# A change to a kernel

A Trainium2 kernel in raw Bass for eight cores. Each change is traced through the code before it is run; then its result is given, and at the end why.

## The inputs

From the reference program:

~~~python
D_MODEL = 1024
BATCH = 8
SEQ = 4096
DEPTH = 1
CHUNK = 64
Q_BLOCK = 128
MIX_WIDTH = D_MODEL
GLA_WIDTH = MIX_WIDTH // 2
DSA_WIDTH = MIX_WIDTH - GLA_WIDTH
GLA_HEADS = 4
GLA_DV = GLA_WIDTH // GLA_HEADS
GLA_DK = GLA_DV // 2
GLA_QK = GLA_HEADS * GLA_DK
GLA_LOWRANK = 16
GLA_TAU = 16.0
DSA_HEADS = 8
DSA_DH = DSA_WIDTH // DSA_HEADS
IDX_HEADS = 8
IDX_DIM = 64
TOPK_MAX = 256
D_FF = 2816
LN_EPS = 1e-5
RMS_EPS = 1e-6
DEEPNORM_ALPHA = (2.0 * DEPTH) ** 0.25
DEEPNORM_BETA = (8.0 * DEPTH) ** -0.25
IN_SPLITS = (GLA_QK, GLA_QK, GLA_WIDTH, GLA_WIDTH, GLA_LOWRANK,
             DSA_WIDTH, DSA_WIDTH, DSA_WIDTH, IDX_HEADS * IDX_DIM, IDX_DIM, IDX_HEADS)
IN_TOTAL = 2 * GLA_QK + 2 * GLA_WIDTH + GLA_LOWRANK + 3 * DSA_WIDTH + IDX_HEADS * IDX_DIM + IDX_DIM + IDX_HEADS
def setup_inputs(seed: int = 0) -> dict:
    key = jax.random.key(seed)
    ks = jax.random.split(key, 17)
    nrm = lambda k, shape, fan_in, gain=1.0: jax.random.normal(k, shape, jnp.float32) * (gain * fan_in ** -0.5)
    return {
        "x": jax.random.normal(ks[0], (BATCH, SEQ, D_MODEL), jnp.float32),
        "w_in": nrm(ks[1], (DEPTH, D_MODEL, IN_TOTAL), D_MODEL),
        "w_gla_a2": nrm(ks[2], (DEPTH, GLA_LOWRANK, GLA_QK), GLA_LOWRANK),
        "b_gla_a": 0.1 * jax.random.normal(ks[3], (DEPTH, GLA_QK), jnp.float32),
        "gla_norm_g": 1.0 + 0.02 * jax.random.normal(ks[4], (DEPTH, GLA_DV), jnp.float32),
        "w_out": nrm(ks[5], (DEPTH, MIX_WIDTH, D_MODEL), MIX_WIDTH, DEEPNORM_BETA),
        "ffn1_w_gu": nrm(ks[6], (DEPTH, D_MODEL, 2 * D_FF), D_MODEL),
        "ffn1_w_down": nrm(ks[7], (DEPTH, D_FF, D_MODEL), D_FF, DEEPNORM_BETA),
        "ffn2_w_gu": nrm(ks[8], (DEPTH, D_MODEL, 2 * D_FF), D_MODEL),
        "ffn2_w_down": nrm(ks[9], (DEPTH, D_FF, D_MODEL), D_FF, DEEPNORM_BETA),
        "ln1_g": 1.0 + 0.02 * jax.random.normal(ks[10], (DEPTH, D_MODEL), jnp.float32),
        "ln1_b": 0.02 * jax.random.normal(ks[11], (DEPTH, D_MODEL), jnp.float32),
        "ln2_g": 1.0 + 0.02 * jax.random.normal(ks[12], (DEPTH, D_MODEL), jnp.float32),
        "ln2_b": 0.02 * jax.random.normal(ks[13], (DEPTH, D_MODEL), jnp.float32),
        "ln3_g": 1.0 + 0.02 * jax.random.normal(ks[14], (DEPTH, D_MODEL), jnp.float32),
        "ln3_b": 0.02 * jax.random.normal(ks[15], (DEPTH, D_MODEL), jnp.float32),
    }
~~~

## The kernel

This version passes the check below. Parts that the changes do not touch are left out, as marked.

~~~python
from contextlib import ExitStack
import numpy as np
import concourse.bass as bass
import concourse.mybir as mybir
from concourse.alu_op_type import AluOpType as ALU
from concourse.bass_utils import run_bass_kernel_spmd
F32 = mybir.dt.float32
BF16 = mybir.dt.bfloat16
AF = mybir.ActivationFunctionType
AX = mybir.AxisListType
D = 1024
DFF = 2816
NFC = 22
SEQ = 4096
NCORES = 8
STK = 512
ALPHA = 2.0 ** 0.25
C_FFN = 0.25 / ALPHA
C_MIX = 1.0 / ALPHA
# ... lines 20 to 28 left out
O_G1, O_D1, O_PJ, O_WO, O_G2, O_D2 = 0, 22, 34, 50, 54, 76
# ... lines 30 to 43 left out
FILLS = [("ik", 7, 1, 0), ("iq0", 1, 1, 0), ("iq1", 2, 0, 1), ("iq2", 0, 1, 0), ("iq3", 7, 0, 1), ("iw", 1, 0, 1),
         ("dq0", 2, 1, 0), ("dq1", 0, 1, 0), ("dq2", 7, 1, 0), ("dq3", 1, 1, 0), ("wt", 2, 0, 1),
         ("dk0", 0, 1, 0), ("dk1", 7, 1, 0), ("dk2", 1, 1, 0), ("dk3", 2, 1, 0),
         ("gq0", 0, 0, 1), ("gq1", 7, 0, 1), ("gk0", 1, 0, 1), ("gk1", 2, 0, 1)]
FILLS += [("gv%d" % t, (0, 7, 1, 2)[t], 1, 0) for t in range(4)]
FILLS += [("kt0", 0, 1, 0), ("kt1", 7, 0, 1)]
# ... lines 50 to 52 left out
CA = [sum(f[2] for f in FILLS[:n + 1]) for n in range(len(FILLS))]
CV = [sum(f[3] for f in FILLS[:n + 1]) for n in range(len(FILLS))]
TA, TV = CA[-1], CV[-1]
CHUNK_OF = {"ga": 0, "ik": 0, "iq": 1, "iw": 3, "dq": 4, "dk": 6, "gq": 8, "gk": 9, "gv": 10, "gg": 12, "dv": 14}
CHUNK_END = ["ik", "iq1", "iq3", "iw", "dq1", "dq3", "dk1", "dk3", "gq1", "gk1", None, "gv3", None, "gg3", None, "dv3"]
def build(T):
    NST = T // STK
# ... lines 60 to 78 left out
    res = sb("res", [128, 4, D], F32)
# ... lines 80 to 87 left out
    gb = sb("gb", [128, 2, D], F32)
# ... lines 89 to 110 left out
    th = [gub[:, 0:512], gub[:, 512:1024]]
# ... lines 112 to 132 left out
    lnvr, lnrs, lnnm = sm(56, 60), sm(60, 64), sm(64, 68)
# ... lines 134 to 138 left out
    psum = es.enter_context(nc.psum_tensor("ps", [128, 4096], F32))
    ps = [psum[:, i * 512:(i + 1) * 512] for i in range(8)]
# ... lines 141 to 155 left out
    a_xT, a_th, a_uc, a_nrm = sem("a_xT"), sem("a_th"), sem("a_uc"), sem("a_nrm")
    a_pj, a_gg, a_gaT, a_dln, a_dE = sem("a_pj"), sem("a_gg"), sem("a_gaT"), sem("a_dln"), sem("a_dE")
# ... lines 158 to 163 left out
    v_sg, v_mask, v_om, v_wo = sem("v_sg"), sem("v_mask"), sem("v_om"), sem("v_wo")
    l_init, l_v, l_ln, l_g, l_gs, l_aT, l_rs, l_gp = (sem("l_init"), sem("l_v"), sem("l_ln"), sem("l_g"), sem("l_gs"), sem("l_aT"),
                                                 sem("l_rs"), sem("l_gp"))
    block = es.enter_context(nc.Block())
    SLOTS = range(-1, NST + 1)
    def has_dsa(s):
        return 0 <= s < NST
    def ffns(s):
        return ([(s - 1, 1)] if s >= 1 else []) + ([(s + 1, 0)] if s + 1 < NST else [])
    FNO, LNO, TRO, LDO, STO = {}, {}, {}, {}, {}
    for s_ in SLOTS:
        if s_ >= 1:
            LNO[s_ - 1, 1] = len(LNO)
            TRO["y", s_ - 1] = len(TRO)
            LDO["h", s_ - 1] = len(LDO)
        for s2, k_ in ffns(s_):
            if k_ == 0:
                TRO["x", s2] = len(TRO)
                LDO["x", s2] = len(LDO)
            FNO[s2, k_] = len(FNO)
            LNO[s2, 2 * k_] = len(LNO)
            if k_ == 0:
                TRO["h", s2] = len(TRO)
    for s_ in SLOTS:
        for s2, k_ in ffns(s_):
            STO["o" if k_ else "h", s2] = len(STO)
    def rows(d, s):
        return d[s * STK:(s + 1) * STK, :].rearrange("(a p) d -> a p d", p=128)
    def n_rel(qb):
        return sum(8 * (q // 4 + 1) for q in range(qb))
    def n_kt(qb):
        return sum(q // 4 + 1 for q in range(qb))
    def n_kb(qb):
        return sum(q + 1 for q in range(qb))
    def n_vp(qb):
        return sum(q // 2 + 1 for q in range(qb))
# ... lines 200 to 213 stand in the diff
        for t in range(-1, 4):
            q = min(left, quota[t + 1] if t < 3 else left)
            if t == 2:
                q = max(0, left - last)
            qb = 4 * s + t
            main = [("y", t, 0, 0)] if t < 0 and s else []
            if t < 3:
                main += [("sel", t + 1, b, 7) for b in range(2 * (s + 1) + 1)]
            if t < 0:
                main += [("gA", t, 0, 10), ("gI", t, 0, 10)] + [("gO", t, i, 6) for i in range(4)] + [("gT", t, 0, 0)]
            else:
                main += [("att", t, u, 5) for u in range(qb + 1)] + [("pv", t, 0, 4)]
            want = sum(m[3] for m in main)
            f = min(1.0, q / want) if t < 3 else 1.0
            done = 0.0
            for kind, tt, i, n in main:
                k = min(int(done + n * f) - int(done), q)
                done += n * f
# ... lines 232 to 237 stand in the diff
                q -= k
                left -= k
            if t >= 0:
                us.append(("om", t, 0, 0))
        while left > 0:
            k = min(8, left)
            us.append(("tail", 4, 0, k))
            left -= k
        return us
    def events(s):
        ev, at = [], 0
        for n, (s2, k) in enumerate(ffns(s)):
            if k == 0:
                ev += [(at + c + 1, "xT", (s2, k), c) for c in range(8)]
                at += MM_XT
            ev += [(at + 16 * fc + 8, "th", (s2, k), fc) for fc in range(NFC)]
            ev += [(at + 16 * fc + 16, "uc", (s2, k), fc) for fc in range(NFC)]
            if k == 1 and len(ffns(s)) > 1:
                ev.append((at + 16 * NFC + 16, "xs", ffns(s)[1], 0))
            for dh in range(2):
# ... lines 258 to 272 stand in the diff
        return out
# ... lines 274 to 282 stand in the diff
            for o in range(34):
                first = 16 * o if o < O_D1 else 352 + (o - O_D1) // 6 * 88 + (o - O_D1) % 6 * 16
                todo.append((at_ + first, ("f", FNO[s2, k_], o, (O_G2 if k_ else O_G1) + o)))
            at_ += MM_FFN
        at_ = 0
        for kind_, t_, u_, n_ in units(s_):
            u_ = u_ - 1 if kind_ == "att" else 4 * s_ + t_
            if kind_ in ("att", "pv") and u_ >= 0 and u_ % 2 == 0:
                LOADS.append(("v", 4 * s_ + t_, u_ // 2, None))
            at_ += n_
            while todo and todo[0][0] < at_:
                LOADS.append(todo.pop(0)[1])
        LOADS += [w_ for _, w_ in todo]
    W = [w_ for w_ in LOADS if w_[0] != "v"]
    FIRST = {}
    for w_ in W:
        FIRST.setdefault(w_[3], len(FIRST))
    CAST = sorted(FIRST, key=lambda c: FIRST[c])
    WPOS = {w_[:3]: j_ for j_, w_ in enumerate(W)}
    VORD = [w_[1:3] for w_ in LOADS if w_[0] == "v"]
    def fill_wait(e, s, n):
        if FILLS[n][2]:
# ... lines 305 to 310 stand in the diff
                return m
        return None
    def chunk_read(e, j):
        kind, n, o, _c = W[j]
        if kind == "f" and o < O_D1:
            e.wait_ge(p_u, n * NFC + o + 1)
        elif kind == "f":
            d = o - O_D1
            if d % 6 == 5:
                e.wait_ge(p_dn, 8 * n + 4 * (d // 6) + 4)
# ... lines 321 to 330 left out
    def _(pe):
# ... lines 332 to 336 left out
        def turned(kind, s):
            tr = TRO[kind, s]
            if kind == "x":
                pe.wait_ge(d_xs, 16 * (s + 1))
            else:
                pe.wait_ge(a_nrm, 4 * (LNO[s, 0 if kind == "h" else 1] + 1))
            for c in range(8):
                if c >= 4:
                    pe.wait_ge(v_xT if c % 2 else a_xT, 4 * tr + (c - 4) // 2 + 1)
                for t4 in range(4):
                    o = ps[c % 4][:, t4 * 128:(t4 + 1) * 128]
                    if kind == "x":
                        ins = pe.matmul(o, xs[:, t4, c * 128:(c + 1) * 128], identb[:], start=t4 == 0, stop=t4 == 3)
                    else:
                        ins = pe.transpose(o, res[:, t4, c * 128:(c + 1) * 128], identf)
                ins.then_inc(p_tr, 1)
                yield
        def ffn(s, k):
            n = FNO[s, k]
            xT = xTs[s % 2]
# ... lines 357 to 359 left out
            for fc in range(NFC):
                f = n * NFC + fc
                wv = weights("f", n, fc).rearrange("p (c f) -> p c f", c=8)
# ... lines 363 to 365 left out
                for c in range(8):
                    ins = pe.matmul(ps[bg], wv[:, c, 0:128], xT[:, c, :], start=c == 0, stop=c == 7)
# ... lines 368 to 372 left out
                for c in range(8):
                    ins = pe.matmul(ps[bu], wv[:, c, 128:256], xT[:, c, :], start=c == 0, stop=c == 7)
# ... lines 375 to 379 left out
            for dh in range(2):
                for g in range(6):
                    wv = weights("f", n, O_D1 + 6 * dh + g).rearrange("p (i f) -> p i f", i=4)
                    for i in range(min(4, NFC - 4 * g)):
# ... lines 384 to 386 left out
                        for t4 in range(4):
                            if dh == 1 and fc == 0:
                                pe.wait_ge(v_res, 8 * n + t4 + 1)
                            ins = pe.matmul(ps[t4], aT[:, fc, t4 * 128:(t4 + 1) * 128], wv[:, i, :],
# ... lines 391 to 396 left out
        def stream(s):
            for s2, k in ffns(s):
                if k == 0:
                    if s2 >= 2:
                        pe.wait_ge(v_res, 8 * FNO[s2 - 2, 1] + 8)
                    yield from turned("x", s2)
                yield from ffn(s2, k)
        def projection(s):
            xT = xTs[s % 2]
# ... lines 406 to 411 left out
            wv = weights("p", s, 0).rearrange("p (c f) -> p c f", c=8)
            for c in range(8):
                ins = pe.matmul(ps[0], wv[:, c, 0:128], xT[:, c, :], start=c == 0, stop=c == 7)
            ins.then_inc(p_ga, 1)
            for n in range(len(FILLS)):
# ... lines 417 to 427 left out
                elif kind == "kt":
                    fill_wait(pe, s, FIX["gk1"])
# ... lines 430 to 435 left out
                elif kind == "iw":
                    wv = weights("p", s, CHUNK_OF[kind]).rearrange("p (c f) -> p c f", c=8)
                    for t4 in range(4):
                        for c in range(8):
                            ins = pe.matmul(ps[bank][:, t4 * 8:t4 * 8 + 8], xT[:, c, t4 * 128:(t4 + 1) * 128],
                                            wv[:, c, 0:8], start=t4 == 0 and c == 0, stop=t4 == 3 and c == 7)
                elif kind in ("gv", "gg", "dv"):
                    if name[2] != "0":
                        continue
                    for i in range(2):
                        wv = weights("p", s, CHUNK_OF[kind] + i).rearrange("p (c f) -> p c f", c=8)
                        for t4 in range(4):
# ... lines 448 to 451 left out
                            for c in range(8):
                                ins = pe.matmul(ps[b4][:, i * 256:(i + 1) * 256], xT[:, c, t4 * 128:(t4 + 1) * 128],
                                                wv[:, c, :], start=i == 0 and c == 0, stop=i == 1 and c == 7)
# ... lines 455 to 459 left out
                else:
                    p = int(name[2]) if len(name) > 2 else 1
                    wv = weights("p", s, CHUNK_OF[kind] + p // 2).rearrange("p (c f) -> p c f", c=8)
                    for c in range(8):
                        ins = pe.matmul(ps[bank], wv[:, c, p % 2 * 128:(p % 2 + 1) * 128], xT[:, c, :],
                                        start=c == 0, stop=c == 7)
                ins.then_inc(p_pj, 1)
                if name == "ik":
                    pe.wait_ge(a_gaT, s + 1)
                    for t4 in range(4):
# ... lines 470 to 475 stand in the diff
                        for t4 in range(4):
                            ins = pe.matmul(ps[5 + p][:, t4 * 128:(t4 + 1) * 128], spt[:, t4, p * 128:(p + 1) * 128],
                                            trin, start=t4 == 0, stop=t4 == 3)
                    ins.then_inc(p_dec, 1)
            for n in range(len(FILLS) - 4, len(FILLS)):
                fill_wait(pe, s, n)
            pe.wait_ge(a_dE, s + 1)
        def gla(s, kind, i):
            if kind == "gA":
                pe.wait_ge(a_acc, n_kt(4 * s + 1))
            for t4 in range(4) if kind != "gO" else (i,):
                gi = 4 * s + t4
                tsl = slice(t4 * 128, (t4 + 1) * 128)
                if kind == "gA":
# ... lines 490 to 493 left out
                elif kind == "gI":
# ... lines 495 to 499 left out
                elif kind == "gO":
# ... lines 501 to 517 left out
        def select(s, t4, b):
            qb = 4 * s + t4
            N = (qb + 1) * 128
            nb = 2 * (s + 1)
# ... lines 522 to 531 left out
            if b < nb:
# ... lines 533 to 590 left out
            qb = 4 * s + t4
            pe.wait_ge(v_om, qb + 1)
            for i in range(4):
                ins = pe.matmul(ps[4][:, i * 128:(i + 1) * 128], omx[:, i * 128:(i + 1) * 128], identb[:],
                                start=i == 0, stop=i == 3)
            ins.then_inc(p_om, 1)
        def wout(s):
            xT = xTs[s % 2]
            pe.wait_ge(a_gT, 4 * s + 4)
            pe.wait_ge(a_omT, 4 * s + 4)
# ... lines 601 to 614 stand in the diff
        pe.wait_ge(d_cf, 16)
        pe.wait_ge(v_id, 1)
# ... lines 617 to 625 stand in the diff
                elif kind == "att":
                    attend(s, t, i)
                elif kind == "pv":
                    pv(s, t, 4 * s + t)
                elif kind == "om":
                    om(s, t)
# ... lines 632 to 646 stand in the diff
            tr = TRO[kind, s]
            act.wait_ge(p_tr, 8 * tr + c + 1)
            dst = xTs[s % 2][:, c, :]
            if kind == "x":
                act.activation(dst, ps[c % 4], AF.Copy).then_inc(a_xT, 1)
            else:
# ... lines 653 to 665 stand in the diff
                act.wait_ge(p_g, f + 1)
                if i >= 2:
                    act.wait_ge(l_aT, f - 1)
                act.activation(th[i % 2], ps[(0, 2)[i % 2]], AF.Tanh, scale=0.5).then_inc(a_th, 1)
            elif kind == "uc":
                f = FNO[which] * NFC + i
                act.wait_ge(p_u, f + 1)
                if i >= 2:
                    act.wait_ge(l_aT, f - 1)
                act.activation(uc[i % 2], ps[(1, 3)[i % 2]], AF.Copy).then_inc(a_uc, 1)
# ... lines 676 to 682 stand in the diff
                act.wait_ge(v_mask, 4 * s)
            act.wait_ge(p_ga, s + 1)
            act.activation(gaT, ps[0], AF.Copy).then_inc(a_gaT, 1)
            for n in range(len(FILLS)):
                name, bank, na, _nv = FILLS[n]
                kind = name.rstrip("0123456789")
                pv = ps[bank]
                if kind == "gg":
                    t4 = int(name[2])
                    act.wait_ge(p_pj, s * len(FILLS) + n + 1)
# ... lines 693 to 698 stand in the diff
                if kind == "ik":
                    dst = Kix[:, tok0:tok0 + STK]
                elif kind == "iq":
                    dst, pv = qi[:, :, int(name[2]), :], pv.rearrange("p (g q) -> p g q", g=16)
                elif kind == "dq":
                    dst = qT[:, int(name[2]), :]
                elif kind == "dk":
                    dst = Kc[:, int(name[2]), tok0:tok0 + STK]
                elif kind == "gv":
                    dst = vg[:, int(name[2]), :]
# ... lines 709 to 714 left out
                if name == "iq0":
                    act.wait_ge(v_dadd, s + 1)
                    act.activation(spt, spt, AF.Exp, scale=-1.0).then_inc(a_self, 1)
                    act.wait_ge(a_self, s + 1)
                    act.activation(spt, spt, AF.Ln, bias=one).then_inc(a_dln, 1)
                if name == "dq0":
# ... lines 721 to 725 left out
                    act.activation(E2, cum, AF.Exp, scale=-1.0).then_inc(a_dE, 1)
        def state(s, t4):
# ... lines 728 to 732 left out
            act.activation(Sbt[:, nxt, 0, :], Sst[:, 0, :], AF.Identity, scale=dlast[:, s % 2, 0, t4:t4 + 1])
            act.activation(Sbt[:, nxt, 1, :], Sst[:, 1, :], AF.Identity,
                           scale=dlast[:, s % 2, 1, t4:t4 + 1]).then_inc(a_Sb, 1)
        def gla(s, kind, i):
            if kind == "gI":
                for t4 in range(3):
                    state(s, t4)
            elif kind == "gO":
# ... lines 741 to 748 left out
            elif kind == "gT":
# ... lines 750 to 753 left out
        def select(s, t4, b):
# ... lines 755 to 759 left out
            if b < 2 * (s + 1):
                ncol = min(512, N - b // 2 * 512)
                for g in range(4):
# ... lines 763 to 766 left out
                    act.activation(rhb[:, i % 8, 0:ncol], ps[4 + i % 3][:, 0:ncol], AF.Relu,
                                   scale=wabs[:, t4, r, g:g + 1]).then_inc(a_rel, 1)
# ... lines 769 to 773 left out
        def attend(s, t4, u):
            u0 = n_kb(4 * s + t4)
            act.wait_ge(p_lg, u0 + u + 1)
            if u0 + u >= 2:
                act.wait_ge(p_pv, u0 + u - 1)
            act.activation(PT[:, u % 2, :], psum[:, 4 * 512:6 * 512], AF.Exp, scale=0.125).then_inc(a_exp, 1)
        def om(s, t4):
            act.wait_ge(p_om, 4 * s + t4 + 1)
            act.activation(xTs[s % 2][:, 4:8, t4 * 128:(t4 + 1) * 128], ps[4].rearrange("p (a t) -> p a t", a=4),
                           AF.Copy).then_inc(a_omT, 1)
        act.wait_ge(l_init, 1)
        act.wait_ge(d_cf, 16)
# ... lines 786 to 793 stand in the diff
                elif kind == "att":
                    attend(s, t, i)
                elif kind == "om":
                    om(s, t)
# ... lines 798 to 810 stand in the diff
        def after_own():
            dve.wait_ge(v_self, own[0])
        def mine(ins):
            ins.then_inc(v_self, 1)
            own[0] += 1
        def turned(kind, s, c):
            tr = TRO[kind, s]
            dve.wait_ge(p_tr, 8 * tr + c + 1)
            dst = xTs[s % 2][:, c, :]
            if kind == "x":
                dve.tensor_copy(dst, ps[c % 4]).then_inc(v_xT, 1)
            else:
                k = 0 if kind == "h" else 1
                dve.tensor_scalar(dst, ps[c % 4], lncol[:, k, 0, c:c + 1], lncol[:, k, 1, c:c + 1], ALU.mult,
                                  ALU.add).then_inc(v_xT, 1)
        def statistics(s, k):
            ln = LNO[s, k]
            if ln:
                dve.wait_ge(a_nrm, 4 * ln)
            for t4 in range(4):
                mine(dve.bn_stats(lnst[:, 12 * t4:12 * t4 + 6], res[:, t4, 0:512]))
                mine(dve.bn_stats(lnst[:, 12 * t4 + 6:12 * t4 + 12], res[:, t4, 512:1024]))
            after_own()
            for t4 in range(4):
                mine(dve.bn_aggr(lnmv[:, t4, :], lnst[:, 12 * t4:12 * t4 + 12]))
            after_own()
            dve.tensor_scalar(lnvr, lnmv[:, :, 1], EPS_LN, None, ALU.add).then_inc(v_var, 1)
        def mean_term(s, k):
            ln = LNO[s, k]
            dve.wait_ge(l_rs, ln + 1)
            dve.scalar_tensor_tensor(lnnm, lnmv[:, :, 0], -1.0, lnrs, ALU.mult, ALU.mult).then_inc(v_nmr, 1)
        def event(s, kind, which, i):
            n = FNO[which]
            if kind == "th":
                f = n * NFC + i
                dve.wait_ge(a_th, f + 1)
                dve.scalar_tensor_tensor(th[i % 2], th[i % 2], 1.0, ps[(0, 2)[i % 2]], ALU.add,
                                         ALU.mult).then_inc(v_t, 1)
            elif kind == "ev":
                dh, t4 = i // 4, i % 4
                dve.wait_ge(p_dn, 8 * n + i + 1)
                if dh == 0:
                    if which[1] == 0:
                        dve.wait_ge(d_ld[t4], 16 * (LDO["x", which[0]] + 1))
                    else:
                        dve.wait_ge(l_ln, 4 * LNO[which[0], 1] + t4 + 1)
                r = res[:, t4, dh * 512:(dh + 1) * 512]
                dve.scalar_tensor_tensor(r, ps[t4], C_FFN, r, ALU.mult, ALU.add).then_inc(v_res, 1)
            elif kind == "st":
                dve.wait_ge(v_res, 8 * n + 8)
                statistics(which[0], 2 * which[1])
            elif kind == "nm":
                mean_term(which[0], 2 * which[1])
            elif kind == "xT" and i % 2 == 1:
                turned("x", which[0], i)
        def projection(s):
# ... lines 867 to 869 left out
            for n in range(len(FILLS)):
# ... lines 871 to 876 left out
                if kind == "gq":
                    p = int(name[2])
                    dve.wait_ge(a_dE, s + 1)
                    for hh in range(2):
                        r = slice(hh * 64, (hh + 1) * 64)
                        ins = dve.scalar_tensor_tensor(qgbd[r, p, :, hh * 128:(hh + 1) * 128],
                                                       pv[r, :].rearrange("p (a t) -> p a t", a=4), 0.125,
                                                       E1[r, p, :].rearrange("p (a t) -> p a t", a=4),
                                                       ALU.mult, ALU.mult)
                elif kind == "gk":
                    p = int(name[2])
                    ins = dve.tensor_tensor(kgT[:, p, :], pv, E2[:, p, :], ALU.mult)
# ... lines 889 to 892 left out
                elif kind == "gg":
                    t4 = int(name[2])
                    dve.wait_ge(a_gg, 4 * s + t4 + 1)
                    ins = dve.scalar_tensor_tensor(th[t4 % 2], th[t4 % 2], 1.0, pv, ALU.add, ALU.mult)
                elif kind == "iw":
                    ins = dve.tensor_tensor(
                        wgrp, pv[:, 0:32].rearrange("p (t h) -> p t h", t=4).unsqueeze(3).to_broadcast([128, 4, 8, 4]),
                        grpm.unsqueeze(1).unsqueeze(1).to_broadcast([128, 4, 8, 4]), ALU.mult)
                else:
                    wt = pv[:, 0:128].rearrange("p (t h g) -> p t h g", t=4, h=8)
                    for p in range(4):
                        r = slice(32 * p, 32 * p + 32)
                        mine(dve.tensor_scalar(wsgn[r], wt[r, :, 2 * p:2 * p + 2, :], 0.0, 2.0, ALU.is_ge, ALU.mult))
                    after_own()
                    mine(dve.tensor_scalar(wsgn[:], wsgn[:], -1.0, None, ALU.add))
                    after_own()
                    for p in range(4):
                        r = slice(32 * p, 32 * p + 32)
# ... lines 911 to 916 stand in the diff
                        ALU.mult).then_inc(v_sg, 1)
        def gla(s, kind, i):
            if kind == "gA":
                for t4 in range(4):
                    dve.wait_ge(p_gA, 4 * s + t4 + 1)
                    dve.tensor_tensor(ATt[:, t4, :].rearrange("p (h t) -> p h t", h=4),
                                      ps[4 + t4].rearrange("p (h t) -> p h t", h=4),
                                      cmask.unsqueeze(1).to_broadcast([128, 4, 128]), ALU.mult).then_inc(v_AT, 1)
            elif kind == "gI":
                for t4 in range(4):
# ... lines 927 to 932 left out
                    for p in range(2):
                        for hh in range(2):
                            r = slice(hh * 64, (hh + 1) * 64)
                            ins = dve.scalar_tensor_tensor(Sst[r, p, :], Sst[r, p, :], dlast[r, b, p, tp:tp + 1],
                                                           ps[4 + t4][r, p * 256 + hh * 128:p * 256 + (hh + 1) * 128],
                                                           ALU.mult, ALU.add)
# ... lines 939 to 942 left out
            elif kind == "gO" and i == 3:
                dve.wait_ge(a_sq, 4 * s + 4)
                dve.tensor_scalar(gss, gss, 4.0 / 128.0, 4.0 * RMS_EPS, ALU.mult, ALU.add).then_inc(v_gss, 1)
            elif kind == "gT":
                dve.wait_ge(l_gp, s + 1)
                dve.wait_ge(l_gs, 4 * s + 4)
                for t4 in range(4):
                    for h in range(4):
                        hsl = slice(h * 128, (h + 1) * 128)
                        ins = dve.scalar_tensor_tensor(gsil[:, t4, hsl], ps[4 + t4][:, hsl],
                                                       grs[:, 4 * t4 + h:4 * t4 + h + 1], gsil[:, t4, hsl],
                                                       ALU.mult, ALU.mult)
                    ins.then_inc(v_og, 1)
        def search(s, t4):
# ... lines 957 to 963 left out
            if qb >= 2:
# ... lines 965 to 980 left out
                mine(dve.tensor_scalar(cc, cc, 0.5, None, ALU.mult))
                mine(dve.tensor_scalar(h0, h0, 0.5, None, ALU.mult))
                after_own()
                mine(dve.tensor_scalar(hk, pow2, h0, None, ALU.mult))
                after_own()
                yield 1.5
                for k in range(KIT):
# ... lines 988 to 991 left out
                    mine(dve.scalar_tensor_tensor(cc, pm, hk[:, k:k + 1], cc, ALU.mult, ALU.add))
# ... lines 993 to 999 left out
        def mask(s, t4):
# ... lines 1001 to 1006 left out
            dve.tensor_scalar(mb[:, 0:N], accs[qb % 2][:, 0:N], sm(166, 167) if qb >= 2 else tauc, NEG, ALU.is_lt,
                              ALU.mult).then_inc(v_mask, 1)
        def output(s, t4):
# ... lines 1010 to 1018 left out
            for b in range(2):
                ins = dve.tensor_tensor(omx[:, b * 256:(b + 1) * 256].rearrange("p (h e) -> p h e", e=64),
                                        pv[:, b, :, 0:64], rd[:, b, :].unsqueeze(2).to_broadcast([128, 4, 64]),
                                        ALU.mult)
            ins.then_inc(v_om, 1)
        def wout(s):
            for j in range(4):
                for t4 in range(4):
                    n = 4 * j + t4
                    r = res[:, t4, j * 256:(j + 1) * 256]
# ... lines 1029 to 1037 stand in the diff
            clock, mine_clock = 0.0, 0.0
            steps, found = None, False
# ... lines 1040 to 1046 stand in the diff
                        must and masks <= t or mine_clock < upto and not (must and masks > t)):
                    if found:
                        if free < masks:
                            break
                        mask(s, masks)
                        mine_clock += 2.0
                        masks, found = masks + 1, False
                        continue
                    if steps is None:
                        steps = search(s, masks)
                    c = next(steps, None)
                    if c is None:
                        steps, found = None, True
                    else:
                        mine_clock += c
                if must:
                    clock = max(clock, mine_clock + 1.0)
                if ev or kind[0] in "yg" or kind == "pv":
                    mine_clock = max(mine_clock, clock)
                if kind == "sel" and i == 2 * (s + 1):
                    selected = t
# ... lines 1068 to 1073 stand in the diff
                elif kind == "pv":
                    output(s, t)
                    mine_clock += 1.3
                    free = t + 1
                mine_clock += COST.get(kind, 0.0)
                for e in ev:
                    event(s, *e)
                    mine_clock += COST.get(e[0], 0.0)
                clock = max(clock, mine_clock - 6.0)
        dve.wait_ge(d_cf, 16)
        dve.wait_ge(l_init, 1)
        dve.tensor_copy(identb[:], identf).then_inc(v_id, 1)
# ... lines 1086 to 1100 stand in the diff
        def cast(upto):
            while issued[0] < min(upto, NCH):
                i = issued[0]
                if i >= NCV:
                    pool.wait_ge(d_cv[i % NCV], 16 * (i // NCV))
                pool.dma_start(out=wb_d[CAST[i]], in_=ws_d[CAST[i]],
                               max_dma_last_dim=4096).then_inc(d_cv[i % NCV], 16)
                issued[0] += 1
        def load_gb(ln):
            k = {v: key[1] for key, v in LNO.items()}.get(ln)
# ... lines 1111 to 1114 left out
            for j in range(2):
                pool.dma_start(out=gb[:, j, :], in_=lnp_d[2 * k + j]).then_inc(d_gb, 16)
        def gain_bias(s, k):
            ln = LNO[s, k]
            pool.wait_ge(d_gb, 32 * (ln + 1))
            for t4 in range(4):
                r = res[:, t4, :]
                pool.wait_ge(a_nrm, 4 * ln + t4 + 1)
                if k < 2:
                    pool.wait_ge(p_tr, 8 * TRO["y" if k else "h", s] + 8)
                pool.tensor_tensor(r, r, gb[:, 0, :], ALU.mult).then_inc(l_g, 1)
                pool.wait_ge(l_g, 4 * ln + t4 + 1)
                pool.tensor_tensor(r, r, gb[:, 1, :], ALU.add).then_inc(l_ln, 1)
# ... lines 1128 to 1132 left out
        def rsqrt(s, k):
            pool.wait_ge(v_var, LNO[s, k] + 1)
            pool.tensor_tensor(lnrs, lnvr, mhalf[:, 0:4], ALU.pow).then_inc(l_rs, 1)
# ... lines 1136 to 1138 left out
        def event(s, kind, which, i):
            if kind == "uc":
                f = FNO[which] * NFC + i
                pool.wait_ge(v_t, f + 1)
                pool.wait_ge(a_uc, f + 1)
                if i == 0 and s >= 0:
                    pool.wait_ge(d_vs, 32 * min(s + 1, NST))
                pool.tensor_tensor(aT[:, i, :], th[i % 2], uc[i % 2], ALU.mult).then_inc(l_aT, 1)
# ... lines 1147 to 1150 left out
            elif kind == "xs":
                pool.wait_ge(l_aT, (FNO[which[0] - 2, 1] + 1) * NFC)
                stage_x(which[0])
            elif kind == "rs":
                rsqrt(which[0], 2 * which[1])
            elif kind == "gb" and which[1] == 1:
                gain_bias(which[0], 2)
        stage_x(0)
        cast(NCV)
        pool.memset(Sst[:], 0.0)
        pool.memset(Sbt[:], 0.0)
        pool.memset(dlast, 1.0)
        pool.memset(mhalf, -0.5)
        pool.memset(tauc, -1e29)
        pool.memset(qgbd[:], 0.0).then_inc(l_init, 1)
        load_gb(0)
# ... lines 1167 to 1172 stand in the diff
                                       th[t4 % 2].rearrange("p (h v) -> p h v", h=4),
                                       gn.unsqueeze(1).to_broadcast([128, 4, 128]), ALU.mult).then_inc(l_gs, 1)
                pool.wait_ge(l_v, s + 1)
                pool.wait_ge(a_pj, (s + 1) * TA)
                for a in range(2):
                    pool.dma_start(out=v_d[2 * s + a], in_=vst[:, 2 * a:2 * a + 2, :]).then_inc(d_vs, 16)
# ... lines 1179 to 1186 stand in the diff
                    pool.wait_ge(v_gss, s + 1)
                    pool.tensor_tensor(grs, gss, mhalf, ALU.pow).then_inc(l_gp, 1)
                for ev in evs:
                    event(s, *ev)
            if s + 1 < NST:
                gain_bias(s + 1, 0)
            if s < 0:
                cast(54)
        for t4 in range(4):
            pool.wait_ge(d_st[t4], 16 * len(STO))
    @block.sync
    def _(sp):
        def load_rows(kind, s, stored):
            for t4 in range(4):
                if stored is not None:
                    sp.wait_ge(d_st[t4], 16 * (STO[stored] + 1))
                src = rows(x_d, s)[t4] if kind == "x" else hs_d[s % 2, t4]
                sp.dma_start(out=res[:, t4, :], in_=src).then_inc(d_ld[t4], 16)
        sp.dma_start(out=cf[:], in_=cf_d).then_inc(d_cf, 16)
        load_rows("x", 0, None)
        seen, nv = set(), 0
        for kind, n, o, c in LOADS:
# ... lines 1209 to 1214 left out
                sp.dma_start(out=Vr[:, nv % NVP, :, :], in_=v_d[o]).then_inc(d_v[nv % NVP], 16)
                nv += 1
                continue
            j = WPOS[kind, n, o]
            if j >= RING:
                chunk_read(sp, j - RING)
            if c not in seen:
                sp.wait_ge(d_cv[FIRST[c] % NCV], 16 * (FIRST[c] // NCV + 1))
                seen.add(c)
            sp.dma_start(out=ring[:, j % RING, :], in_=wb_d[c]).then_inc(d_w[j % RING], 16)
# ... lines 1225 to 1233 stand in the diff
def _chunk_cols(w, cols_list):
    out = np.zeros((128, 8, 256), np.float32)
    o = 0
    for cols in cols_list:
        sel = w[:, cols]
        n = sel.shape[1]
        out[:, :, o:o + n] = sel.reshape(8, 128, n).transpose(1, 0, 2)
        o += n
    return out.reshape(128, 2048)
def _build_ws(w_in, w_out, w_gu1, w_d1, w_gu2, w_d2):
# ... lines 1244 to 1292 left out
def _run(inputs, T, trace=False):
# ... lines 1294 to 1306 left out
    nb = x.shape[0]
    in_maps = [{"x": np.ascontiguousarray(x[b, :T]), "ws": ws, "cf": cf, "lnp": lnp} for b in range(nb)]
    res = run_bass_kernel_spmd(nc, in_maps, core_ids=list(range(nb)), trace=trace)
    return res
def kernel(**inputs):
    res = _run(inputs, SEQ)
    out = np.stack([np.asarray(r["out"], np.float32) for r in res.results], 0)
    return out
~~~

## The check

Each version is built for the chip and then run in the instruction-level simulator with its race detector on. The run must end, and the outputs must be finite and agree with the reference within bounds. A version can fail by a data race, a semaphore race, a deadlock, NaN or inf, wrong values, a read of memory that it has not written, or a refusal by the build. The simulator fills memory that was never written with NaN and refuses most reads of bytes that still belong to an earlier tile.

## Change 1, to the kernel above

~~~diff
--- before.py
+++ after.py
@@ -200,14 +200,15 @@
     def units(s):
         total = sum(MM_FFN + (MM_XT if k == 0 else 0) for _, k in ffns(s))
         if not has_dsa(s):
-            return ([("y", 4, 0, 0)] if s >= 1 else []) + [("tail", 4, 0, 8)] * (-(-total // 8))
+            return (([("y", 4, 0, 0)] if s >= 1 else []) + [("tail", 4, 0, 8)] * (-(-total // 8)) +
+                    ([("hT", 4, c, 0) for c in range(8)] if s < 0 else []))
         us, left = [], total
         def slack(t):
             n = (4 * s + t + 2) * 128
             v = 14 * (n * 1.04e-3 + 0.8) + (25 if t < 0 else 10)
             p = 1.75 * (s + 1) + (0.95 * (4 * s + t + 1) if t >= 0 else 10)
             return max(0, (v - p) / 0.23)
-        last = min(left, 5 * max(0, 4 * s - 4)) if s + 1 < NST else min(left, 100)
+        last = min(left, 5 * max(0, 4 * s - (10 if s + 1 < NST else 16)))
         sl = [slack(t) for t in range(-1, 3)]
         extra = (total - last - sum(sl)) / 4
         quota = [int(x + extra) for x in sl] if extra > 0 else [int(x * (total - last) / sum(sl)) for x in sl]
@@ -232,6 +233,8 @@
                 us.append((kind, tt, i, k))
                 q -= k
                 left -= k
+                if kind == "att" and t == 3 and i > qb - 4 and s + 1 < NST:
+                    us += [("hT", t, 2 * (i - qb + 3) + c, 0) for c in range(2)]
             while q > 0:
                 k = min(8, q)
                 us.append(("tail", t, 0, k))
@@ -258,15 +261,18 @@
                 ev += [(at + 352 + 88 * (dh + 1), "ev", (s2, k), 4 * dh + t4) for t4 in range(4)]
             at += MM_FFN
             ev += [(at, "st", (s2, k), 0), (at + 24, "rs", (s2, k), 0), (at + 28, "nm", (s2, k), 0),
-                   (at + 32, "nr", (s2, k), 0), (at + 40, "gb", (s2, k), 0)]
+                   (at + 52, "gb", (s2, k), 0)]
+            ev += [(at + 32 + 5 * t4, "nr", (s2, k), t4) for t4 in range(4)]
         return sorted(ev, key=lambda e: e[0])
     def due(s):
         us, ev = units(s), events(s)
         out, at, j = [], 0, 0
+        total = sum(u[3] for u in us)
         for i, u in enumerate(us):
-            at += u[3]
+            at += 5 if u[0] == "att" and at >= total else u[3]
+            end = i == len(us) - 1 or us[i + 1][:1] + us[i + 1][2:] == ("hT", 0, 0)
             here = []
-            while j < len(ev) and (ev[j][0] <= at or i == len(us) - 1):
+            while j < len(ev) and (ev[j][0] <= at or end):
                 here.append(ev[j][1:])
                 j += 1
             out.append(here)
@@ -274,9 +280,11 @@
     LOADS = []
     for s_ in SLOTS:
         if has_dsa(s_):
-            LOADS += [("p", s_, o, O_PJ + o) for o in range(16)]
+            LOADS += [("p", s_, o, O_PJ + o) for o in range(10)]
         if s_ >= 1:
             LOADS += [("w", s_ - 1, o, O_WO + o) for o in range(4)]
+        if has_dsa(s_):
+            LOADS += [("p", s_, o, O_PJ + o) for o in range(10, 16)]
         todo, at_ = [], 0
         for s2, k_ in ffns(s_):
             at_ += MM_XT if k_ == 0 else 0
@@ -305,6 +313,8 @@
             e.wait_ge(a_pj, s * TA + CA[n])
         if FILLS[n][3]:
             e.wait_ge(v_pj, s * TV + CV[n])
+    def banks_wo(s):
+        return range(3, 7) if s < NST - 1 else range(8)
     def fill_before(n):
         for m in range(n - 1, -1, -1):
             if FILLS[m][1] == FILLS[n][1]:
@@ -470,6 +480,9 @@
                         ins = pe.matmul(ps[3 + t4 // 2][:, t4 % 2 * 256:(t4 % 2 + 1) * 256],
                                         gaT[:, t4 * 128:(t4 + 1) * 128], wa2p, start=t4 % 2 == 0, stop=t4 % 2 == 1)
                     ins.then_inc(p_gate, 1)
+                if name == "gk1" and s:
+                    pe.wait_ge(a_dE, s + 1)
+                    wout(s - 1)
                 if name == "dq0":
                     pe.wait_ge(a_dln, s + 1)
                     for p in range(2):
@@ -601,14 +614,15 @@
             pe.wait_ge(v_om, 4 * s + 4)
             if s == NST - 1 and s >= 1:
                 pe.wait_ge(v_res, 8 * FNO[s - 1, 1] + 8)
+            nb = len(banks_wo(s))
             for j in range(4):
                 wv = weights("w", s, j).rearrange("p (c f) -> p c f", c=8)
                 for t4 in range(4):
                     n = 4 * j + t4
-                    if n >= 8:
-                        pe.wait_ge(v_wo, 16 * s + n - 7)
+                    if n >= nb:
+                        pe.wait_ge(v_wo, 16 * s + n - nb + 1)
                     for c in range(8):
-                        ins = pe.matmul(ps[n % 8][:, 0:256], xT[:, c, t4 * 128:(t4 + 1) * 128], wv[:, c, :],
+                        ins = pe.matmul(ps[banks_wo(s)[n % nb]][:, 0:256], xT[:, c, t4 * 128:(t4 + 1) * 128], wv[:, c, :],
                                         start=c == 0, stop=c == 7)
                     ins.then_inc(p_wo, 1)
             pe.wait_ge(v_wo, 16 * s + 16)
@@ -617,9 +631,10 @@
         for s in SLOTS:
             if has_dsa(s):
                 projection(s)
-            if s >= 1:
+            elif s == NST:
                 wout(s - 1)
             feed = stream(s)
+            rows_h = turned("h", s + 1) if s + 1 < NST else None
             for kind, t, i, n in units(s):
                 if kind == "sel":
                     select(s, t, i)
@@ -632,15 +647,12 @@
                 elif kind == "y":
                     for _ in turned("y", s - 1):
                         pass
+                elif kind == "hT":
+                    next(rows_h, None)
                 elif kind != "tail":
                     gla(s, kind, i)
                 for _ in range(n):
                     next(feed, None)
-            for _ in feed:
-                pass
-            if s + 1 < NST:
-                for _ in turned("h", s + 1):
-                    pass
     @block.scalar
     def _(act):
         def turned(kind, s, c):
@@ -653,13 +665,11 @@
                 k = 0 if kind == "h" else 1
                 act.activation(dst, ps[c % 4], AF.Identity, scale=lncol[:, k, 0, c:c + 1],
                                bias=lncol[:, k, 1, c:c + 1]).then_inc(a_xT, 1)
-        def normalise(s, k):
+        def normalise(s, k, t4):
             ln = LNO[s, k]
             act.wait_ge(v_nmr, ln + 1)
-            for t4 in range(4):
-                r = res[:, t4, :]
-                act.activation(r, r, AF.Identity, scale=lnrs[:, t4:t4 + 1],
-                               bias=lnnm[:, t4:t4 + 1]).then_inc(a_nrm, 1)
+            r = res[:, t4, :]
+            act.activation(r, r, AF.Identity, scale=lnrs[:, t4:t4 + 1], bias=lnnm[:, t4:t4 + 1]).then_inc(a_nrm, 1)
         def event(s, kind, which, i):
             if kind == "th":
                 f = FNO[which] * NFC + i
@@ -676,7 +686,7 @@
             elif kind == "xT" and i % 2 == 0:
                 turned("x", which[0], i)
             elif kind == "nr":
-                normalise(which[0], 2 * which[1])
+                normalise(which[0], 2 * which[1], i)
         def projection(s):
             tok0 = s * STK
             if s:
@@ -693,6 +703,9 @@
                     if t4 >= 2:
                         act.wait_ge(l_gs, 4 * s + t4 - 1)
                     act.activation(th[t4 % 2], pv, AF.Tanh, scale=0.5).then_inc(a_gg, 1)
+                if name == "gg3" and s:
+                    for t4 in range(4):
+                        normalise(s - 1, 1, t4)
                 if not na:
                     continue
                 act.wait_ge(p_pj, s * len(FILLS) + n + 1)
@@ -786,8 +799,9 @@
         for s in SLOTS:
             if has_dsa(s):
                 projection(s)
-            if s >= 1:
-                normalise(s - 1, 1)
+            if s == NST:
+                for t4 in range(4):
+                    normalise(s - 1, 1, t4)
             for (kind, t, i, _n), evs in zip(units(s), due(s)):
                 if kind == "sel":
                     select(s, t, i)
@@ -798,13 +812,13 @@
                 elif kind == "y":
                     for c in range(0, 8, 2):
                         turned("y", s - 1, c)
+                elif kind == "hT":
+                    if i % 2 == 0:
+                        turned("h", s + 1, i)
                 elif kind[0] == "g":
                     gla(s, kind, i)
                 for ev in evs:
                     event(s, *ev)
-            if s + 1 < NST:
-                for c in range(0, 8, 2):
-                    turned("h", s + 1, c)
     @block.vector
     def _(dve):
         own = [0]
@@ -911,6 +925,12 @@
                         ins = dve.scalar_tensor_tensor(wabs[r], wt[r, :, 2 * p:2 * p + 2, :], C_IDX, wsgn[r],
                                                        ALU.mult, ALU.mult)
                 ins.then_inc(v_pj, 1)
+                if name == "gk1" and s:
+                    wout(s - 1)
+                    dve.wait_ge(v_wo, 16 * s)
+                    statistics(s - 1, 1)
+                if name == "kt1" and s:
+                    mean_term(s - 1, 1)
                 if kind == "wt":
                     dve.tensor_tensor(Ssg[:], wsgn[:].rearrange("p t r g -> p (t r g)").unsqueeze(2).to_broadcast(
                         [128, 32, 32]), selm[:, 0:32].unsqueeze(1).to_broadcast([128, 32, 32]),
@@ -1029,9 +1049,10 @@
                     dve.wait_ge(p_wo, 16 * s + n + 1)
                     if j == 0:
                         dve.wait_ge(d_ld[t4], 16 * (LDO["h", s] + 1))
-                    dve.scalar_tensor_tensor(r, ps[n % 8][:, 0:256], C_MIX, r, ALU.mult,
+                    dve.scalar_tensor_tensor(r, ps[banks_wo(s)[n % len(banks_wo(s))]][:, 0:256], C_MIX, r, ALU.mult,
                                              ALU.add).then_inc(v_wo, 1)
-        COST = {"th": 0.7, "ev": 0.7, "st": 7.5, "nm": 0.3, "xT": 0.35, "gA": 6.0, "gI": 4.5, "gO": 0.3, "gT": 4.5, "y": 3.0}
+        COST = {"th": 0.7, "ev": 0.7, "st": 7.5, "nm": 0.3, "xT": 0.35, "gA": 6.0, "gI": 4.5, "gO": 0.3, "gT": 4.5, "y": 3.0,
+                "hT": 0.4}
         def dsa(s):
             us, evs = units(s), due(s)
             selected, free, masks = -1, -1, 0
@@ -1040,7 +1061,7 @@
             for (kind, t, i, n), ev in zip(us, evs):
                 must = kind == "att" and i == 0
                 start = clock
-                clock += {"sel": max(0.9 + 0.23 * n, 2.6), "att": max(1.2 + 0.23 * n, 1.95), "y": 8.0}.get(
+                clock += {"sel": max(0.9 + 0.23 * n, 2.6), "att": max(1.2 + 0.23 * n, 1.95), "y": 8.0, "hT": 1.0}.get(
                     kind, 0.23 * n + (1.0 if kind[0] == "g" else 0.0))
                 upto = start if kind[0] in "yg" else clock
                 while has_dsa(s) and masks < 4 and selected >= masks and (
@@ -1068,6 +1089,9 @@
                 elif kind == "y":
                     for c in range(1, 8, 2):
                         turned("y", s - 1, c)
+                elif kind == "hT":
+                    if i % 2 == 1:
+                        turned("h", s + 1, i)
                 elif kind[0] == "g":
                     gla(s, kind, i)
                     free = 0 if kind == "gT" else free
@@ -1086,15 +1110,12 @@
         for s in SLOTS:
             if has_dsa(s):
                 projection(s)
-            if s >= 1:
+            if s == NST:
                 wout(s - 1)
                 dve.wait_ge(v_wo, 16 * s)
                 statistics(s - 1, 1)
                 mean_term(s - 1, 1)
             dsa(s)
-            if s + 1 < NST:
-                for c in range(1, 8, 2):
-                    turned("h", s + 1, c)
     @block.gpsimd
     def _(pool):
         issued = [0]
@@ -1167,6 +1188,8 @@
         for s in SLOTS:
             if has_dsa(s):
                 pool.memset(vst[:, :, :].rearrange("p t (h e) -> p t h e", e=65)[:, :, :, 64:65], 1.0).then_inc(l_v, 1)
+                if s:
+                    rsqrt(s - 1, 1)
                 for t4 in range(4):
                     pool.wait_ge(v_pj, s * TV + CV[FIX["gg%d" % t4]])
                     pool.tensor_tensor(gsil[:, t4, :].rearrange("p (h v) -> p h v", h=4),
@@ -1179,8 +1202,9 @@
                 if s == 0 and NST > 1:
                     pool.wait_ge(l_gs, 4)
                     stage_x(1)
+            if s == NST:
+                rsqrt(s - 1, 1)
             if s >= 1:
-                rsqrt(s - 1, 1)
                 gain_bias(s - 1, 1)
             for (kind, t, i, _n), evs in zip(units(s), due(s)):
                 if kind == "gO" and i == 3:
@@ -1225,9 +1249,9 @@
             for s in range(1, NST):
                 if (kind, n, o) == ("f", FNO[s, 0], 12):
                     load_rows("x", s, ("h", 0) if s == 1 else ("o", s - 2))
-            if kind == "p" and n >= 1 and o == 8:
-                load_rows("h", n - 1, ("h", n))
-            if (kind, n, o) == ("w", NST - 1, 0):
+            if kind == "w" and n < NST - 1 and o == 0:
+                load_rows("h", n, ("h", n + 1))
+            if (kind, n, o) == ("w", NST - 1, 2):
                 load_rows("h", NST - 1, ("o", NST - 2) if NST > 1 else ("h", 0))
     es.close()
     return nc
~~~

### Trace

1. The hunks in diff order:
- `units`: slot -1 gains eight `hT` units; `last` changes; two `hT` units follow each of the last four `att` units of t=3 when `s + 1 < NST`.
- `events`: `nr` becomes four events at `at + 32 + 5 * t4`; `gb` moves from +40 to +52.
- `due`: `att` units past `total` count 5; everything left is flushed before `hT` 0.
- `LOADS`: p0-9, w0-3, p10-15.
- `banks_wo`: PSUM banks 3-6, or all eight for the last tile.
- PE: `wout(s - 1)` after `gk1`; `hT` pulls `rows_h`; the final drain of `feed` goes.
- ACT: `normalise` per t4, called at `gg3`; `hT`.
- DVE: `wout` and `statistics` after `gk1`, `mean_term` after `kt1`; `hT`.
- Pool: `rsqrt(s - 1, 1)` before the gg work.
- SP: the h rows load after w0, or after w2 for the last tile.

2. `hT` indices. With qb = 4s+3, `i > qb - 4` gives i = 4s..4s+3, and `2 * (i - qb + 3) + c` gives 0,1 / 2,3 / 4,5 / 6,7. For s=0, i runs 0..3, all of t=3. All eight rows appear, in order. ACT takes the even and DVE the odd, matching the PE waits `v_xT if c % 2 else a_xT`. TRO in slot s is y, x, h, the order of the PE calls, so `p_tr` stays monotone.

3. Is the FFN exhausted before the first transposition, with `for _ in feed` gone? For t=2, `q = max(0, left - last)`, so t=3 starts with left = last = 5*max(0, 4s-10). With f = 1.0 each `att` takes 5.
- s=1, 2: last is 0, so nothing remains.
- s=6: last is 70, used by units 0..13; `hT` starts after unit 24.

So all `total` calls of `next(feed)` precede it. `total` counts MM_FFN and MM_XT; the event offsets 16*22 + 2*88 = 528 agree with one call per matmul. Whether the last `p_dn` increment stands before its `yield` is in a part left out. An `ev` event waits for each of the eight `p_dn` counts, and `then_inc` on `ins` inside the t4 loop is the natural form. `turned` prints `ins.then_inc(p_tr, 1)` before its `yield`. The printed lines show no lost increment.

4. Do the events fall before `hT`? At s=6, `at` equals total after unit 13, then units 14..24 add 11*5 = 55, past `gb` at +52. For s=0 everything is flushed by `end` at unit 0: the next tuple reduces to `("hT", 0, 0)`. In slot -1 the last `tail` is likewise flushed. Sorted order is st, rs, nm, nr 0..3, gb. Does PE at `hT` 0 form a cycle? PE waits `a_nrm`; ACT needs `v_nmr`; DVE needs `l_rs`; Pool needs `v_var`; DVE needs `v_res`, hence `p_dn`, already issued. ACT reaches `nr` only after its `attend` of the same unit, which needs `p_lg` and `p_pv` of u0+u-1, both from PE work before `hT`. DVE has made mask 3 by `att` 0 of t=3. The chain closes without a loop.

5. Banks for `hT`: `ps[c % 4]`, 0-3. Attention's exponent reads `psum[:, 4 * 512:6 * 512]`, and no `sel` runs in t=3. The down-projection banks 0-3 were read by `ev` on DVE; `a_nrm` follows `st`, which waits `v_res >= 8 * n + 8`. The destination `xTs[(s + 1) % 2]` was last read by the FFN matmuls, ahead of the transposes on PE, whose matmuls complete in program order by the Trainium skill's TensorE page. `om` writes `xTs[s % 2]`, the other buffer. The old loop stood after `om`; does bank 4 lose an order? ACT's copy of bank 4 precedes its `a_gaT` increment in a strict FIFO, and PE waits `a_gaT` before the gate product writes bank 4. Closed.

6. Banks 3-6 for the moved `wout`. Gate products use banks 3 and 4; DVE's addition raises `v_dadd`, waited by ACT before `spt`'s exponent. Decay uses 5 and 6, read by ACT up to `a_dE`. PE has `pe.wait_ge(a_dE, s + 1)` ahead of `wout(s - 1)`, covering both pairs. The fills around it (gk0, gk1 in 1, 2; gv in 0, 7, 1, 2; kt in 0, 7) avoid 3-6. Later writers follow the closing `pe.wait_ge(v_wo, 16 * s + 16)`.

7. Slot reuse: n=4 waits `v_wo >= 16s+1`, the read of n=0 from bank 3; n=9 waits 16s+6, the read of n=5 from bank 4; n=15 waits 16s+12, the read of n=11. With eight banks, n=8 waits 16s+1, as formerly. DVE uses the same `banks_wo(s)[n % len(...)]`. PE therefore never writes the bank being read, so the collision that the Trainium skill's PSUM page describes does not arise.

8. Weights and rows. PE consumes chunk 9 at gk1, then w0-3, then chunk 10 at gv; `LOADS` matches. `CAST` is ordered by first use: 34 + 16 + 4 = 54, so `cast(54)` still covers the w chunks. Rows: after w0 SP runs `load_rows("h", n, ("h", n + 1))`. That store follows `gain_bias(s, 0)`, which ends Pool's slot s-1 once its eight transposes are issued, so no later work is required. It also proves that `res` is free; `STO` has "o" of s-2 before "h" of s. DVE waits `d_ld` at j=0. LDO is h(s-1), then x(s+1), as on SP. For the last tile, PE can write eight blocks from w0 and w1; SP passes w2, then loads rows after "o" of NST-2, which needs nothing from `wout`. The size of RING is not printed, but w2 needs only earlier chunks read.

9. Layer-norm chain in the projection. DVE: gk1, `wout`, `v_wo >= 16s`, `statistics(s - 1, 1)`. That first waits `a_nrm >= 4 * ln`, and the preceding norm is (s, 0), finished before `hT`. Pool's `rsqrt` waits `v_var`, ahead of its wait for gg; DVE's `mean_term` at kt1 waits `l_rs`; ACT's gg3 waits `v_nmr`. Does ACT stall something needed sooner? kt1 stands before the gg fills, `CHUNK_END` placing gg after gv, and gk needs from ACT `a_dE`, issued at dq0, and the copies of dk2 and dk3, which also stand before gg3. ACT has already issued its gg3 tanh, so DVE's gg3 is free. `nv` is 1 for gk1 and kt1, so a skip of fills without DVE work does not drop them. Pool's `vst` memset stays ahead of its new wait.

10. `wout(s - 1)` reads `xTs[(s - 1) % 2]`; its next writer is `y`, after the projection. `a_gT` and `a_omT` were raised in slot s-1. Slot NST still calls `wout`, `statistics`, `mean_term`, `rsqrt` and `normalise` in the old order, so each norm happens once: slots 1..NST-1 in the projection, NST outside it.

11. The split `nr`: each call does one t4 and one `a_nrm` increment, four per norm. Could Pool's `gb` run ahead of them? It waits `a_nrm >= 4 * ln + t4 + 1`, and 47 precedes 52. SP's x load after chunk 12 of the next FFN waits for that "o" store; PE can reach 13*16 = 208 matmuls with the chunks loaded, well beyond 52. No stall.

12. Weighing: all the deciding printed waits hold. The riskiest new access is `wout` in banks 3-6 amid the projection, closed by `pe.wait_ge(a_dE, s + 1)` before it and the `v_wo` wait after it. Next is the removed drain of `feed`, closed by `last` and the exact unit count. What remains open are unprinted bank tables and the final `yield` position. The forecast is a pass.

Verdict before the run: it passes the check (chance of passing: 80 in 100).

### Result

The version failed with a data race.

~~~text
RaceCondition: Single-core race (core 0)
WRITE(sb_gub) without proper synchronization with prior op READ(sb_gub) which is Pool instruction #189, but this WRITE is only synchronized with Pool instructions through #188.
Prior Instruction I-49199 :  PL TensorTensor out=[dt.bfloat16@sb_gsil_set+1024:[[2048, 128], [1, 512]]] in=[dt.float32@sb_gub_set:[[2048, 128], [1, 512]], dt.float32@sb_cf_set+896:[[1220, 128], [0, 4], [1, 128]]] op=AluOpType.mult  update:S[l_gs]++1
Current Instruction I-34038 : ACT Activation out=[dt.float32@sb_gub_set:[[2048, 128], [1, 512]]] in=[dt.float32@ps_set:[[4096, 128], [1, 512]], 0, 0.5, 0] func=ActivationFunctionType.Tanh  update:S[a_th]++1
~~~

## Trying a fix

The earlier operation is Pool instruction #189, the product into `gsil` at 1024: t4 = 2, reading `th[0]`. The write is the FFN `Tanh` from bank 0 into `th[0]`, event `th` with i = 0, which waits only `p_g`. ACT's `gg3` waits `l_gs >= 4 * s + 2`, so it covers t4 = 0 and 1, up to #188. Formerly Pool ran `rsqrt(s - 1, 1)` after all four products, and ACT's `normalise` followed it through `l_rs` and `v_nmr`. The hunk that moves `rsqrt` ahead of them removed that order. Slot 0 keeps one through `stage_x(1)` and `d_xs`. `th[1]`, read for t4 = 3, has the same gap. ACT must wait for all four products before the slot's first FFN `Tanh`; moving `rsqrt` back would undo the early normalisation and close a cycle at `gg3`.

~~~diff
--- before.py
+++ after.py
@@ -677,4 +677,6 @@
                 if i >= 2:
                     act.wait_ge(l_aT, f - 1)
+                if i == 0 and s >= 0:
+                    act.wait_ge(l_gs, 4 * min(s + 1, NST))
                 act.activation(th[i % 2], ps[(0, 2)[i % 2]], AF.Tanh, scale=0.5).then_inc(a_th, 1)
             elif kind == "uc":
~~~

The count 4 * (s + 1) is reached by the slot's fourth product, so both halves of `th` are free before i = 0, and i = 1 follows on ACT. Pool needs only `v_pj`, `v_var` and earlier work, all issued before ACT leaves the projection, so no cycle appears. In slot NST the count stays 4 * NST. The risk is another buffer in left-out lines that relied on the late `rsqrt`, or a fault elsewhere that this race hid. Chance of passing: 77 in 100.

The patched version passed the check.

The pass confirms that the lost order was the fault, and the wait restores it; the patched version was not run on a chip. It cures the fault and keeps the early normalisation. "ACT must wait for all four products" is too strong: i = 0 writes `th[0]` and needs 4 * s + 3, only i = 1 needs the fourth, so exact counts at each would do. The "cycle at `gg3`" would close at `kt1`, where DVE waits `l_rs`.

## Why change 1 failed

A semaphore chain protects an earlier read only if the increment that starts it is raised by the reading instruction itself or by one ordered after that read. The old chain into ACT began after Pool's products and so protected the last two by position alone; no wait of ACT before the FFN's first `Tanh` counted them. The rule is the check's; the Trainium skill's overview also calls unsynchronised concurrent access to the same memory a real hazard, so a chip could overwrite `th[0]` early (not run).

The trace in hindsight. Step 9 went wrong. It followed the move of `rsqrt` ("Pool's `rsqrt` waits `v_var`, ahead of its wait for gg") only for a cycle, and assumed that the old position carried no other order. No step visited `th`, although step 1 listed the `rsqrt` hunk and ACT's gg3 lines.

Two printed places showed it: `th = [gub[:, 0:512], gub[:, 512:1024]]` is shared by the gg fills and the FFN, and ACT's `th` event has `if i >= 2:` before its only wait on Pool. gT on DVE waits `l_gs, 4 * s + 4`, but in `units` it follows `sel` units that already take FFN matmuls, so it does not help.

Step 12's "all the deciding printed waits hold" is therefore false: the FFN's first two `th` events had no wait that covered the last two products. The counts in steps 2 to 4, 7 and 11 recount correctly.

To carry over. When a change moves an instruction that raises a semaphore earlier on its engine, list the instructions it used to follow. Check that every later writer of the buffers they read, and every later reader or writer of the buffers they wrote, is still ordered after them.
